# A change to a kernel

A Trainium2 kernel in raw Bass. Each change is traced through the code before it is run; then its result is given, and at the end why.

## The inputs

From the reference program:

~~~python
D_MODEL = 1024
BATCH = 1
SEQ = 512
DEPTH = 1
CONV_CH = D_MODEL
CONV_WIDTH = 31
N_HEADS = 16
HEAD_DIM = 64
ATTN_DIM = N_HEADS * HEAD_DIM
DILATION_GROUPS = ((128, 1), (512, 4), (2048, 16))
ATTN_BLOCK = 128
D_FF = 2816
FFN_CONV_WIDTH = 3
EPS = 1e-6
SPLITS = (2 * CONV_CH, 2 * CONV_CH + ATTN_DIM, 2 * CONV_CH + 2 * ATTN_DIM, 2 * CONV_CH + 3 * ATTN_DIM)
IN_COLS = 2 * CONV_CH + 3 * ATTN_DIM + 2 * D_MODEL
DEPTH_2 = 2
CHUNK = 64
Q_BLOCK = 128
N_MIXERS = 3
HEAD_DIM_2 = D_MODEL // N_HEADS
INNER = N_HEADS * HEAD_DIM_2
IDX_HEADS = 8
IDX_DIM = 64
TOPK_MAX = 256
DIFF_HEADS = N_HEADS // 2
DIFF_DIM = HEAD_DIM_2
ROPE_THETA = 10000.0
LN_EPS = 1e-5
RMS_EPS = 1e-5
ALPHA = (2.0 * DEPTH_2) ** 0.25
BETA = (8.0 * DEPTH_2) ** -0.25
A_IN = 4 * INNER + IDX_HEADS * IDX_DIM + IDX_HEADS + IDX_DIM
B_IN = 4 * INNER
C_IN = 4 * INNER
_drawn_inputs = setup_inputs
def setup_inputs(seed=0):
    out = dict(first_inputs(seed))
    for name, value in second_inputs(seed + 1).items():
        if name != "x":
            out[name + "_2"] = value
    return out
def setup_inputs(seed=0):
    import zlib
    import numpy as np
    out = dict(_drawn_inputs(seed))
    spreads = {}
    factors = {'gate_b': 8.0, 'conv_b': 3.847, 'q_norm_g': 3.914, 'k_norm_g': 3.407, 'ffn_conv_b': 3.867}
    for name, (base, spread) in spreads.items():
        noise = np.random.default_rng([zlib.crc32(name.encode()), seed]).standard_normal(out[name].shape)
        drawn = base * np.exp(spread * noise) if base else spread * noise
        out[name] = __import__('jax').numpy.asarray(drawn.astype(out[name].dtype))
    for name, factor in factors.items():
        out[name] = (out[name] * factor).astype(out[name].dtype)
    return out
~~~

## The kernel

This version passes the check below. Parts that the changes do not touch are left out, as marked.

~~~python
from contextlib import ExitStack
import concourse.bass as bass
import numpy as np
from concourse import mybir
ACT = mybir.ActivationFunctionType
ALU = mybir.AluOpType
AX = mybir.AxisListType
F32 = mybir.dt.float32
F32R = mybir.dt.float32r
S, D, KB, TB = 512, 1024, 8, 4
HEADS, HD = 16, 64
TAPS = 31
# ... lines 13 to 24 left out
GATES = tuple(range(8, 16)) + tuple(range(8))
SUM1_AFTER = 6
FRONT = lambda va1, tiles: (tiles("q", 0) + va1[:4] + tiles("k", 0) + va1[4:] + tiles("q", 1) + tiles("g", 0)
                            + tiles("k", 1) + tiles("g", 1) + tiles("g", 2) + tiles("g", 3) + tiles("q", 2)[:1])
G_SLOT = [0] * 11 + [1] + [2, 2, 2, 1]
QK_SLOT = [2] * 11 + [1] + [0] * 4
TURN_US = 2.5
# ... lines 32 to 37 stand in the diff
TILE_BANKS = {"a": (0, 1, 7), "b": (0, 1, 7)}
VECS = [("gate_b", 16), ("conv_w", 8 * TAPS), ("conv_b", 8), ("conv_g", 8), ("g2", 8),
        ("fw", 3 * 2 * NF), ("fb", 2 * NF), ("qg", 1), ("kg", 1)]
# ... lines 41 to 50 left out
TOK = {"q0": ("w_in", 2048), "k0": ("w_in", 3072), "v0": ("w_in", 4096),
       "q1": ("w_in", 2560), "k1": ("w_in", 3584), "v1": ("w_in", 4608),
       "qi": ("w_in_a", 4096), "va0": ("w_in_a", 2048), "va1": ("w_in_a", 2560),
# ... lines 54 to 82 left out
def weave_heads(h, chunks, prep=(), x="", heads=range(16)):
    n = len(chunks) // 2
    c, d = list(chunks[:n]), list(chunks[n:])
    S = [("S" + x, h, u) for u in range(3) if h in heads]
    T = [("T" + x, h - 1, u) for u in range(3) if h - 1 in heads]
    A = [("A" + x, h - 2) for _ in range(1) if h - 2 in heads]
    return S + list(prep[:1]) + c + A + T + list(prep[1:]) + d
def make_plan():
# ... lines 91 to 132 left out
    va0, va1 = wide("va0"), wide("va1")
# ... lines 134 to 157 left out
        at = 0
# ... lines 159 to 173 left out
PLAN = make_plan()
def tiles_in_order():
    seen = []
# ... lines 177 to 191 left out
        self.unit, self.col, self.cols, self.of, self.last, self.size = [], [], [], {}, {}, []
# ... lines 193 to 225 left out
W = Weights()
# ... lines 227 to 253 left out
        elif name in FEAT:
            key = x[:2]
        elif name in ("Pq", "Pk") and x[1] in (0, 4):
            bank[x] = 4 * (x[1] == 0) + "qk".index(name[1])
            continue
        elif name in ("sum", "park", "Pq", "Pk"):
# ... lines 260 to 285 left out
def conv_plan():
    end = PLAN.index(("sum", 1)) - 2
    first, second = PLAN.index(("q1", 0, 0, 4)), PLAN.index(("gate", GATES[0], 0))
    third = PLAN.index(("ao", 0, 0))
    at, n = {}, 0
# ... lines 291 to 299 left out
def square_plan():
    start, end, at = PLAN.index(("ao", 0, 0)), PLAN.index(("sum", 1)) - 1, {}
    done = {TAPS_IN_ORDER[n][0]: i for i in CONV_AT for n in CONV_AT[i] if TAPS_IN_ORDER[n][1] == 0}
    for t in range(8):
        i = max(done[t] + 1, start + t)
        while PLAN[i][0] not in FEAT and i < end:
# ... lines 306 to 309 left out
def turn_plan():
    us = lambda x: 2.7 if x[0] in FEAT or x[0] in TOK else 0.4 if x[0][0] in "ST" else 1.1
    at = {}
    for i, x in enumerate(PLAN):
        if x[0] in ("aq", "ak") and x[2] == 1:
            j, t = i + 1, 0.0
            while t < TURN_US or (PLAN[j - 1][0] != "Sa" and ("Sa", 0, 0) in PLAN[:i]) or PLAN[j][0] == "Sa":
                t += us(PLAN[j])
                j += 1
# ... lines 319 to 326 stand in the diff
        if x[0] in ("S", "Sa") and x[2] == 2:
            at[i + 1 + (PLAN[i + 1][0] in FEAT)] = x[:2]
    return at
NORMAL_AT = normal_plan()
def split_plan():
    at, queue = {}, []
    for i, x in enumerate(PLAN):
        queue += [k + NHL for k in W.freed.get(i, ()) if k + NHL < W.n]
        n = SPLIT_MAX if x[0] in TOK or x[0] in FEAT or i + 1 == len(PLAN) else 0
        at[i], queue = queue[:n], queue[n:]
    assert not queue
    return at
SPLIT_AT = split_plan()
def load_plan():
    at, last, later = {}, 0, 1
# ... lines 342 to 344 left out
        elif x[0] not in FEAT and x[0][0] not in "STAP":
# ... lines 346 to 351 left out
    at = {}
# ... lines 353 to 363 left out
    def tick(self, *steps):
        self.n += self.by
        for s in steps:
            self.value[s if isinstance(s, tuple) else (s,)] = self.n
        return self.sem, self.by
    def at(self, *step):
        return self.sem, self.value.get(step, -1)
# ... lines 371 to 373 left out
    def wait_ge(self, sem, value):
        if self.reached.get(sem.name, 0) < value:
            self.reached[sem.name] = value
            self.e.wait_ge(sem, value)
# ... lines 378 to 383 left out
def build_two_blocks(nc, wst, xt, vecs, idn, bias, rope, ropek, ropef, lnt, scratch, out):
    ctx = ExitStack()
    def place(name, addr, cols, dt=F32):
        hold = nc.sbuf_tensor("below_" + name, [128, addr // 4], F32)
        if addr:
            hold.__enter__()
        own = nc.sbuf_tensor(name, [128, cols], dt)
        t = own.__enter__()
        own.__exit__(None, None, None)
        if addr:
            hold.__exit__(None, None, None)
        return t
    def signal(name, by=1):
        return Signal(ctx.enter_context(nc.semaphore(name)), by)
# ... lines 398 to 404 stand in the diff
    RB = SM + 1024
    rstd_bc = place("rstd_bc", RB, 512)
    A0 = RB + 2048
# ... lines 408 to 414 left out
    AT = XA + 32768
    fresh = [place(f"fresh{i}", AT + 14336 * i, 512, F32R) for i in range(2)]
# ... lines 417 to 421 left out
    UA = PA + 10240
    utab = [place(f"u{i}", UA + 2048 * i, 512) for i in range(2)]
    R = UA + 5120
# ... lines 425 to 427 left out
    banks = [ctx.enter_context(nc.psum_tensor(f"bank{i}", [128, 512], F32)) for i in range(8)]
# ... lines 429 to 450 left out
    acth, actl = place("acth", R + 32768, 4096, F32R), place("actl", AT + 16384, 4096, F32R)
    AS = parts(acth, actl)
    x1 = place("x1", R, 4096)
    mh, ml = place("mh", R + 16384, 4096, F32R), place("ml", R + 49152, 4096, F32R)
# ... lines 455 to 460 left out
    cb = [[place(f"cb{i}{j}", AT + 2080 * 2 * NU + 2048 * (2 * i + j), 512) for j in range(2)] for i in range(NU)]
    ah = [place(f"ah{i}", R + 32768 + 4096 * i, 512, F32R) for i in range(NA)]
# ... lines 463 to 468 stand in the diff
    ropt = place("ropt", RB, 512)
    mtab = place("mtab", UA, 1280)
    ka, kswap = pbuf[1][:, 0:512], pbuf[1][:, 512:1024]
# ... lines 472 to 477 stand in the diff
    ogh, ogl = place("ogh", R, 4096, F32R), place("ogl", R + 16384, 4096, F32R)
    OG = parts(ogh, ogl)
    ropf = place("ropf", R + 43008, 1024)
    turn = [(sgb[7], ob[7]), (place("turn0", RB, 512), place("turn1", R + 47104, 512))]
    turnr = [place("turnr0", R + 30720, 512, F32R), place("turnr1", R + 47104, 512, F32R)]
    halves = {"Pq": fresh, "Pk": tmpr, "aq": [fresh[0], turnr[0]], "ak": [tmpr[1], turnr[1]],
# ... lines 484 to 489 stand in the diff
        return vec[:, VOFF[name] + i:VOFF[name] + i + 1]
    def sm(c, n=4):
# ... lines 492 to 497 left out
    A64, B64 = slice(0, 64), slice(64, 128)
# ... lines 499 to 507 left out
    AC = signal("s_scalar_done")
    DV = signal("s_vector_done")
    PL = signal("s_pool_done")
# ... lines 511 to 513 left out
    LVEC, LID, LSTRICT = signal("s_vec", 16), signal("s_id", 16), signal("s_strict", 16)
# ... lines 515 to 517 left out
    LQI = [signal(f"s_qi{p}", 16) for p in range(4)]
# ... lines 519 to 525 left out
    every = ([PJ, PH, WHI, WLO, WLP, AC, DV, PL, LVEC, LID, LSTRICT, LROPK, LROPT, LROPF] + LX + LW + LFIRST + LU + LX1
             + list(STACK.values()) + LQI + TURN + PARK + sum(LROW, []) + LGB + SX3 + sum(SOUT, []))
    alone = range(W.of["glug", 0][0], W.of["co", 0][0])
# ... lines 529 to 540 stand in the diff
        def feat(x, xs, bank):
            name, t, n = x
            k = W.of[x[:2]][n]
            nk, g = feat_source(name, t)[3] - feat_source(name, t)[2], 4 * n
            cnt = W.cols[k] // 128
            h, l = whi[k % NHL], wlo[k % NHL]
            w.wait_ge(*lo_of(k))
            for i in range(cnt):
                c = slice(128 * i, 128 * i + 128)
# ... lines 550 to 568 left out
        def free(b):
            for sem, value in held.get(b, ()):
                w.wait_ge(sem, value)
# ... lines 572 to 597 left out
        for step, x in enumerate(PLAN):
# ... lines 599 to 667 left out
            elif name == "sum":
# ... lines 669 to 672 left out
                w.wait_ge(*PL.at("const"))
# ... lines 674 to 684 left out
            elif name in ("Pq", "Pk"):
# ... lines 686 to 689 left out
                w.wait_ge(*LID.at(0))
# ... lines 691 to 696 left out
            elif name[0] == "S":
# ... lines 698 to 702 left out
                if name == "Sb":
                    w.wait_ge(*AC.at("strict"))
# ... lines 705 to 708 left out
            elif name[0] == "T":
                h, u = x[1:]
                b = BANK[x]
                free(b)
                w.wait_ge(*(AC if ("S" + name[1:], h) in scaled_on_act else DV).at("p" + name[1:], h))
                turned(part[h % 2] if name == "Tb" else pbuf[h % 2], u, banks[b]).then_inc(*PH.tick(x))
                held[b] = [DV.at("ptl" + name[1:], h, u)]
            elif name[0] == "A":
                h = x[1]
                free(6)
# ... lines 719 to 722 left out
                    V, hv = G[h // 8]["v"], h % 8
                else:
                    for tb in range(TB):
# ... lines 726 to 732 stand in the diff
                free(b)
                w.wait_ge(*DV.at("out", "down2", t))
                for tb in range(TB):
                    m = e.transpose(banks[b][:, 128 * tb:128 * tb + 128], x1[:, 512 * t + 128 * tb:512 * t + 128 * tb + 128],
                                    ident[:, :])
                m.then_inc(*PH.tick(x))
                held[b] = [AC.at("park", t)]
            elif name == "wi":
                b = BANK[x]
                free(b)
                w.wait_ge(*AC.at("wi"))
                for tb in range(TB):
                    m = e.transpose(banks[b][:, 32 * tb:32 * tb + 32], kswap[64:96, 128 * tb:128 * tb + 128], ident[64:96, 64:96])
                m.then_inc(*PH.tick(x))
# ... lines 747 to 759 stand in the diff
                i = 2 + (3 * h + 3 - b) % 4
                free(i)
                w.wait_ge(*LQI[h // 2].at(0))
                w.wait_ge(*DV.at("kil"))
                q = qi_stack[h // 2][h % 2][:, 128 * b:128 * b + 128]
                e.matmul(banks[i][:, 0:n], q, ki_hl[0][:, 0:n], start=True, stop=False)
                e.matmul(banks[i][:, 0:n], q, ki_hl[1][:, 0:n], start=False, stop=True).then_inc(*PH.tick(x))
                held[i] = [AC.at("rel", h, b)]
            elif name == "X":
                tb = x[1]
                for j in range(2):
                    b = BANK[f"oa{j}", tb]
                    free(b)
# ... lines 773 to 778 left out
    def scalar_program(e):
        w = Waits(e)
        def hi_piece(k):
# ... lines 782 to 788 left out
            e.activation(whi[k % NHL][:, 0:n], raw[u % NRAW][:, c:c + n], ACT.Copy).then_inc(*WHI.tick(k))
        def hi_pair(src, scale, dst, c=slice(0, S)):
            return e.activation(dst[:, c], src[:, c], ACT.Copy, scale=scale)
        for kb in range(KB):
            w.wait_ge(*LX[kb].at(0))
            e.activation(XS[kb][0], xr[kb][:, 0:S], ACT.Copy, scale=xr[kb][:, S:S + 1]).then_inc(*AC.tick(("xh", kb)))
# ... lines 795 to 799 left out
            if kb > 0:
                if kb > 3:
                    w.wait_ge(*DV.at("sqa", kb - 3))
                e.activation((sacc if kb == 1 else sq[(kb - 1) % 2])[:, :], xr[kb - 1][:, 0:S], ACT.Square).then_inc(
                    *AC.tick(("sq", kb - 1)))
        w.wait_ge(*DV.at("sqa", 5))
        e.activation(sq[1][:, :], xr[7][:, 0:S], ACT.Square).then_inc(*AC.tick(("sq", 7)))
# ... lines 807 to 812 left out
        def conv_out(t, n):
            w.wait_ge(*DV.at("tap", n))
            e.activation(cbuf[t][:, 30:542], conv_bank(t)[:, :], ACT.Copy).then_inc(*AC.tick(("conv", t)))
        def conv_square(t):
# ... lines 817 to 819 left out
            if t == 0:
                w.wait_ge(*PH.at("A", 15))
            e.activation((cacc if t == 0 else csq[t % 2])[:, :], cbuf[t][:, 30:542], ACT.Square).then_inc(*AC.tick(("csq", t)))
        def normalised_x(kb):
            w.wait_ge(*DV.at("xn", kb))
            w.wait_ge(*PJ.at("used", W.of["v0",][kb]))
            e.activation(XS[kb][0], xr[kb][:, 0:S], ACT.Copy).then_inc(*AC.tick(("xnh", kb)))
# ... lines 827 to 833 left out
        for step, x in enumerate(PLAN):
            name = x[0]
            if name in TOK and x[3] == KB:
# ... lines 837 to 839 left out
                if name[0] in "qk" and name != "qi":
                    g = G[int(name[1])]
                    n = tb + 4 * (name[0] == "k")
                    e.activation(g[name[0]][:, 512 * tb:512 * tb + 512], src[:, :], ACT.Copy).then_inc(*AC.tick(("qc", name, tb)))
# ... lines 844 to 846 left out
                elif name == "v0":
                    vh, _ = v_parts(G[0]["v"], tb)
                    w.wait_ge(*PL.at("rt"))
                    e.activation(vh, heads8(src[:, :]), ACT.Copy, scale=sm(RT)[:, tb:tb + 1]).then_inc(*AC.tick(("vh", name, tb)))
                elif name == "v1":
                    vh, _ = v_parts(G[1]["v"], tb)
                    e.activation(vh, heads8(src[:, :]), ACT.Copy).then_inc(*AC.tick(("vh", name, tb)))
                elif name[0] == "v":
# ... lines 855 to 857 left out
                    e.activation(vh, heads8(src[:, :]), ACT.Copy).then_inc(*AC.tick(("vh", name, tb)))
            elif name in FEAT and W.of[x[:2]][-1] in W.used_in(x):
# ... lines 860 to 874 left out
                elif name == "co":
# ... lines 876 to 878 left out
                    e.activation(MS[t][0], gb[(8 + t) % NGB][:, :], ACT.Copy, scale=0.5).then_inc(*AC.tick(("msh", t)))
                elif name == "wo":
# ... lines 881 to 884 left out
                    e.activation(XS[t][0], xt_, ACT.Copy, scale=col("g2", t)).then_inc(*AC.tick(("x1h", t)))
# ... lines 886 to 889 left out
                    if x != ("upv", 0, 1):
                        ffn_centre(t, int(name == "upg"))
                elif name == "down2":
# ... lines 893 to 898 stand in the diff
                    w.wait_ge(*DV.at("ka"))
                    e.activation(ki_hl[0][A64, :], ka[A64, :], ACT.Copy).then_inc(*AC.tick(("kih", 0)))
                    e.activation(ki_hl[0][B64, :], ka[A64, :], ACT.Copy).then_inc(*AC.tick(("kih", 1)))
                elif name in ("aq", "ak"):
                    n = 2 * t + (name == "ak")
                    f = turn[n % 2][0]
# ... lines 905 to 910 left out
                    else:
                        w.wait_ge(*DV.at("qis", 3))
                    e.activation(f[:, :], src[:, :], ACT.Copy).then_inc(*AC.tick(("turn", n)))
                elif name in ("ag", "bg"):
                    w.wait_ge(*PJ.at(name, t))
                    if name == "ag":
                        w.wait_ge(*(DV.at("out", "ag", t - 1) if t > 0 else DV.at("qis", 3)))
                        e.activation(tmp[0][:, :], src[:, :], ACT.Tanh, scale=0.5).then_inc(*AC.tick(("ag", t)))
                    else:
                        w.wait_ge(*PJ.at("oa1", 3))
                        e.activation(sgb[t][:, :], src[:, :], ACT.Sigmoid).then_inc(*AC.tick(("bg", t)))
                elif name in ("bq", "bk"):
# ... lines 923 to 926 left out
                    else:
                        w.wait_ge(*DV.at("ln0", TB - 1, 1))
# ... lines 929 to 939 stand in the diff
                if which == 1:
                    w.wait_ge(*PH.at("A", 15))
                e.activation((rstd_bc, rc_bc, rstd_bc)[which][:, :], banks[BANK["sum", which]][:, :], ACT.Copy).then_inc(
# ... lines 943 to 945 left out
                if which == 1:
                    for t in range(8):
# ... lines 948 to 953 left out
                        e.activation(AS[t][0], c, ACT.Copy).then_inc(*AC.tick(("ash", t)))
            elif name in ("Pq", "Pk"):
# ... lines 956 to 958 left out
                hi_pair(banks[BANK[x]], col("kg") if name == "Pk" else QGS, halves[name][0]).then_inc(
# ... lines 960 to 979 left out
            elif name[0] == "T":
                h, u = x[1:]
                a, z, js = TUNITS[u]
                w.wait_ge(*PH.at(*x))
                e.activation(pth[:, a:z], banks[BANK[x]][:, 0:z - a], ACT.Copy).then_inc(*AC.tick(("pth" + name[1:], h, u)))
# ... lines 985 to 991 stand in the diff
                if t >= 2:
                    w.wait_ge(*PARK[t - 2].at(0))
                e.activation(parked[t % 2][:, :], banks[BANK[x]][:, :], ACT.Copy).then_inc(*AC.tick(("park", t)))
# ... lines 995 to 1003 stand in the diff
                i = 3 * h + 3 - b
                w.wait_ge(*PH.at(*x))
# ... lines 1006 to 1010 left out
            elif name == "X":
                tb = x[1]
                for j in range(2):
                    hi = xh[:, 2048 * j:2048 * j + 2048].rearrange("p (k x) -> p k x", k=4)[:, :, 128 * tb:128 * tb + 128]
                    src = banks[BANK[f"oa{j}", tb]][:, :].rearrange("p (k x) -> p k x", k=4)
                    w.wait_ge(*PH.at("X", tb, j))
                    e.activation(hi, src, ACT.Copy).then_inc(*AC.tick(("x3h", tb, j)))
# ... lines 1018 to 1036 left out
            if PLAN[step - 1][0] == "upg" and PLAN[step - 1][2] == 1:
# ... lines 1038 to 1046 left out
                e.activation(ah[f % NA][:, :], v[:, :], ACT.Copy).then_inc(*AC.tick(("ah", f)))
            if step in TURN_HIGH_AT:
# ... lines 1049 to 1053 left out
                hi_pair(turn[n % 2][0], 1.0 if k else -HD ** -0.5, halves[("aq", "ak")[k]][0]).then_inc(*AC.tick((("aq", "ak")[k] + "h", p)))
            if x == ("A", 15):
                for p in range(8):
                    w.wait_ge(*DV.at("o", 2 * p + 1))
                    e.activation(OS[p][0], ofull[:, 512 * p:512 * p + 512], ACT.Copy).then_inc(*AC.tick(("osh", p)))
            for y in "ab":
                for p in CLOSE_HIGH[y].get(step, ()):
                    w.wait_ge(*(PL if closed_on_pool(p) else DV).at("closed" + y, p))
                    e.activation(OG[p][0], ob[p][:, :], ACT.Copy, scale=0.5 if y == "a" else 1.0).then_inc(*AC.tick(("ogh" + y, p)))
            for k in SPLIT_AT[step]:
                hi_piece(k)
    def vector_program(e):
        w = Waits(e)
        def lo_piece(k):
            u, c, n = W.unit[k], W.col[k], W.cols[k]
            w.wait_ge(*WHI.at(k))
            e.tensor_tensor(wlo[k % NHL][:, 0:n], raw[u % NRAW][:, c:c + n], whi[k % NHL][:, 0:n].bitcast(F32),
                            ALU.subtract).then_inc(*WLO.tick(k))
# ... lines 1072 to 1075 left out
        def lo_part(dst, src, hi, scale=None):
            if scale is None:
                return e.tensor_tensor(dst, src, hi.bitcast(F32), ALU.subtract)
            return e.scalar_tensor_tensor(out=dst, in0=src, scalar=scale, in1=hi.bitcast(F32), op0=ALU.mult, op1=ALU.subtract)
        def mean_square(bank, which):
            w.wait_ge(*PH.at("sum", which))
            e.tensor_scalar(sm(VAR), bank[:, 0:2 * TB:2], 1.0 / D, EPS, op0=ALU.mult, op1=ALU.add).then_inc(*DV.tick(("var", which)))
# ... lines 1083 to 1102 left out
        def head_scale(name, tb):
            n = tb + 4 * (name[0] == "k")
            st = STAT[n % 4]
            w.wait_ge(*PL.at("qpow", name, tb))
# ... lines 1107 to 1126 left out
        def conv_tap(n):
            t, k = TAPS_IN_ORDER[n]
            if k == 29:
                w.wait_ge(*AC.at("conv0", t))
                w.wait_ge(*PL.at("pad"))
# ... lines 1132 to 1134 left out
            e.scalar_tensor_tensor(out=acc, in0=cbuf[t][:, k:k + 512], scalar=col("conv_w", TAPS * t + k), in1=acc,
                                   op0=ALU.mult, op1=ALU.add).then_inc(*DV.tick(("tap", n)))
        def conv_add(t):
# ... lines 1138 to 1140 left out
            e.tensor_tensor(cacc[:, :], cacc[:, :], csq[t % 2][:, :], ALU.add).then_inc(
# ... lines 1142 to 1147 left out
        def ffn_taps(f, j):
            u, c, ch = ub[f % NU][j], cb[f % NU][j], NF * j + f
            w.wait_ge(*AC.at("fc", f, j))
            w.wait_ge(*PL.at("upad"))
            e.scalar_tensor_tensor(out=c[:, :], in0=u[:, 1:513], scalar=col("fw", 3 * ch + 1), in1=c[:, :],
                                   op0=ALU.mult, op1=ALU.add).then_inc(*DV.tick(("ftap1", f, j)))
            w.wait_ge(*DV.at("ftap1", f, j))
            e.scalar_tensor_tensor(out=c[:, :], in0=u[:, 0:512], scalar=col("fw", 3 * ch), in1=c[:, :],
                                   op0=ALU.mult, op1=ALU.add).then_inc(*DV.tick(("ftap", f, j)))
        def ffn_product(f):
# ... lines 1158 to 1162 left out
            lo_part(al[f % NA][:, :], v[:, :], ah[f % NA][:, :]).then_inc(*DV.tick(("al", f)))
        def top_k(j):
# ... lines 1165 to 1169 left out
            elif op == 0:
                if r == 0:
                    w.wait_ge(*PL.at("edge", b))
# ... lines 1173 to 1177 left out
                e.match_replace(out=wt[b], in_to_replace=best, in_values=wt[b], imm_value=MARK).then_inc(*DV.tick(("topk", j)))
        def rotate(n):
            g = turn[n % 2][1]
# ... lines 1181 to 1187 stand in the diff
        def layer_norm(layer, tb):
            s, row, gb = STAT[tb], rows[layer][tb], lnw[layer]
            w.wait_ge(*DV.at("stat", layer, tb, 1))
            e.bn_aggr(out=s[:, 12:14], in_=s[:, 0:12].rearrange("p (a x) -> p a x", a=2)).then_inc(*DV.tick(("aggr", layer, tb)))
            w.wait_ge(*DV.at("aggr", layer, tb))
            e.tensor_scalar(s[:, 14:15], s[:, 13:14], 1.0, LN_EPS, op0=ALU.mult, op1=ALU.add).then_inc(*DV.tick(("lnvar", layer, tb)))
# ... lines 1194 to 1198 left out
            w.wait_ge(*PL.at("lnpow", layer, tb))
            for j in range(2):
                y = row[:, 512 * j:512 * j + 512]
                w.wait_ge(*DV.at("centred", layer, tb, j))
                e.scalar_tensor_tensor(out=y, in0=y, scalar=s[:, 15:16], in1=gb[:, 1024 + 512 * j:1536 + 512 * j],
                                       op0=ALU.mult, op1=ALU.add).then_inc(*DV.tick((f"ln{layer}", tb, j)))
        for kb in range(KB):
# ... lines 1206 to 1213 left out
            lo_part(XS[kb][1], xr[kb][:, 0:S], XS[kb][0], xr[kb][:, S:S + 1]).then_inc(*DV.tick(("xl", kb)))
# ... lines 1215 to 1217 left out
            if kb > 1:
# ... lines 1219 to 1221 left out
                e.tensor_tensor(sacc[:, :], sacc[:, :], sq[(kb - 1) % 2][:, :], ALU.add).then_inc(*DV.tick(("sqa", kb - 1)))
        w.wait_ge(*AC.at("sq", 7))
        w.wait_ge(*DV.at("sqa", 6))
        e.tensor_tensor(sacc[:, :], sacc[:, :], sq[1][:, :], ALU.add).then_inc(*DV.tick(("sqa", 7), ("acc", 0)))
# ... lines 1226 to 1234 left out
        for step, x in enumerate(PLAN):
# ... lines 1236 to 1242 left out
            if name == "qi" and ended:
# ... lines 1244 to 1253 left out
                e.tensor_tensor(d, d, m, ALU.add).then_inc(*DV.tick(("qis", tb)))
            elif name in ("oa0", "oa1", "ob0", "ob1") and ended:
                layer, c, tb = "ab".index(name[1]), int(name[2]), x[1]
                half = rows[layer][tb][:, 512 * c:512 * c + 512]
                w.wait_ge(*LROW[layer][tb].at(0))
                e.scalar_tensor_tensor(out=half, in0=half, scalar=ALPHA, in1=src[:, :], op0=ALU.mult, op1=ALU.add).then_inc(
                    *DV.tick(("row", name, tb)))
                w.wait_ge(*DV.at("row", name, tb))
                e.bn_stats(out=STAT[tb][:, 6 * c:6 * c + 6], in_=half).then_inc(*DV.tick(("stat", layer, tb, c)))
# ... lines 1263 to 1359 left out
            if ended and name in ("v0", "v1"):
# ... lines 1361 to 1363 left out
                lo_part(vl, heads8(src[:, :]), vh, sm(RT)[:, tb:tb + 1] if name == "v0" else None).then_inc(
                    *DV.tick(("vl", name, tb)))
            elif ended and name in ("va0", "va1", "vb0", "vb1"):
# ... lines 1367 to 1369 left out
                lo_part(vl, heads8(src[:, :]), vh).then_inc(*DV.tick(("vl", name, tb)))
            elif name == "co" and ended:
                t = x[1]
                w.wait_ge(*AC.at("msh", t))
                lo_part(MS[t][1], gb[(8 + t) % NGB][:, :], MS[t][0], 0.5).then_inc(*DV.tick(("msl", t)))
            elif name == "wo" and ended:
                t = x[1]
                w.wait_ge(*AC.at("x1h", t))
                lo_part(XS[t][1], x1[:, 512 * t:512 * t + 512], XS[t][0], col("g2", t)).then_inc(*DV.tick(("x1l", t)))
                if t > 0:
# ... lines 1380 to 1382 left out
                    e.tensor_tensor(sacc2[:, :], sacc2[:, :], sqb[t % 2][:, :], ALU.add).then_inc(
                        *DV.tick(("sqa2", t), *([("acc", 2)] if t == 7 else [])))
            elif name == "down2" and ended:
                t = x[1]
                w.wait_ge(*AC.at("x2h", t))
                lo_part(XS[t][1], x1[:, 512 * t:512 * t + 512], XS[t][0]).then_inc(*DV.tick(("x2l", t)))
# ... lines 1389 to 1395 left out
            elif name == "ag" and ended:
                t = x[1]
                w.wait_ge(*AC.at("ag", t))
                e.scalar_tensor_tensor(out=sgb[t][:, :], in0=tmp[0][:, :], scalar=1.0, in1=src[:, :],
                                       op0=ALU.add, op1=ALU.mult).then_inc(*DV.tick(("out", name, t)))
# ... lines 1401 to 1404 left out
            elif name in ("bq", "bk") and ended:
                t = x[1]
                w.wait_ge(*AC.at(name + "h", t))
                if name == "bq":
                    lo_part(halves[name][1][:, :], src[:, :], halves[name][0][:, :], HD ** -0.5).then_inc(*DV.tick((name + "l", t)))
                else:
                    lo_part(halves[name][1][:, :], src[:, :], halves[name][0][:, :]).then_inc(*DV.tick((name + "l", t)))
            elif name in ("Pq", "Pk"):
                p = x[1]
                w.wait_ge(*AC.at(name + "h", p))
                lo_part(halves[name][1][:, :], banks[BANK[x]][:, :], halves[name][0][:, :],
                        QGS if name == "Pq" else col("kg")).then_inc(*DV.tick((name + "l", p)))
# ... lines 1417 to 1423 stand in the diff
                weight = WI[:, 8 * b + h:8 * b + h + 1]
                w.wait_ge(*AC.at("rel", h, b))
                w.wait_ge(*DV.at("wi"))
                if h == 0:
                    e.tensor_scalar(wt[b], rel[i % 3][:, 0:n], weight, None, op0=ALU.mult).then_inc(*DV.tick(("score", i)))
                else:
                    w.wait_ge(*DV.at("score", i - 3))
                    e.scalar_tensor_tensor(out=wt[b], in0=rel[i % 3][:, 0:n], scalar=weight, in1=wt[b],
                                           op0=ALU.mult, op1=ALU.add).then_inc(*DV.tick(("score", i)))
            elif name == "X":
                tb = x[1]
                for j in range(2):
                    hi, lo = (y[:, 2048 * j:2048 * j + 2048].rearrange("p (k x) -> p k x", k=4)[:, :, 128 * tb:128 * tb + 128]
                              for y in (xh, xl))
                    w.wait_ge(*AC.at("x3h", tb, j))
                    lo_part(lo, banks[BANK[f"oa{j}", tb]][:, :].rearrange("p (k x) -> p k x", k=4), hi).then_inc(
                        *DV.tick(("x3l", tb, j)))
            elif name == "spread" and x[1] == 1:
                w.wait_ge(*AC.at("bc", 1))
                for t in range(8):
# ... lines 1444 to 1446 left out
                    if t > 0:
                        w.wait_ge(*AC.at("ash", t - 1))
                        lo_part(AS[t - 1][1], cbuf[t - 1][:, 30:542], AS[t - 1][0]).then_inc(*DV.tick(("asl", t - 1)))
                w.wait_ge(*AC.at("ash", 7))
                lo_part(AS[7][1], cbuf[7][:, 30:542], AS[7][0]).then_inc(*DV.tick(("asl", 7)))
            elif name[0] == "T":
                h, u = x[1:]
# ... lines 1454 to 1460 stand in the diff
                e.tensor_tensor(y, banks[6][A64, :], y, ALU.add).then_inc(*DV.tick(("o" + name[1:], h)))
            if x in (("v0", 3, 0, 4), ("v0", 3, 4, 8)):
                for kb in range(x[2], x[3]):
                    w.wait_ge(*AC.at("xnh", kb))
                    lo_part(XS[kb][1], xr[kb][:, 0:S], XS[kb][0]).then_inc(*DV.tick(("xnl", kb)))
            if PLAN[step - 1][0] == "Sb":
                h, u = PLAN[step - 1][1:]
# ... lines 1468 to 1480 left out
            if PLAN[step - 1][0] == "upg" and PLAN[step - 1][2] == 1:
                ffn_product(PLAN[step - 1][1])
            if step in TURN_LOW_AT:
                n = TURN_LOW_AT[step]
                p = n // 2
                if n % 2 == 0:
                    w.wait_ge(*AC.at("aqh", p))
                    lo_part(halves["aq"][1][:, :], turn[0][0][:, :], halves["aq"][0][:, :], -HD ** -0.5).then_inc(*DV.tick(("aql", p)))
                else:
                    w.wait_ge(*AC.at("akh", p))
# ... lines 1491 to 1496 stand in the diff
                    lo_part(OS[p][1], ofull[:, 512 * p:512 * p + 512], OS[p][0]).then_inc(*DV.tick(("osl", p)))
            for t in SQUARE_AT.get(step, ()):
                if t > 0:
                    conv_add(t)
            for y in "ab":
                for p in CLOSE_LOW[y].get(step, ()):
                    w.wait_ge(*AC.at("ogh" + y, p))
# ... lines 1504 to 1510 stand in the diff
        w = Waits(e)
        def lo_piece(k):
            u, c, n = W.unit[k], W.col[k], W.cols[k]
            w.wait_ge(*WHI.at(k))
            e.tensor_tensor(wlo[k % NHL][:, 0:n], raw[u % NRAW][:, c:c + n], whi[k % NHL][:, 0:n].bitcast(F32),
                            ALU.subtract).then_inc(*WLP.tick(k))
        def power(dst, src, half):
            return e.tensor_tensor(dst, src, half, ALU.pow)
        e.memset(ones[:, :], 1.0)
        e.memset(small[:, 0:16], -0.5).then_inc(*PL.tick(("const",)))
        w.wait_ge(*PL.at("const"))
        for k in range(NHL):
            if on_pool(k):
                lo_piece(k)
# ... lines 1525 to 1530 stand in the diff
                which = x[1]
                w.wait_ge(*DV.at("var", which))
                power(sm((RT, RC, RC)[which]), sm(VAR), small[:, 0:TB]).then_inc(
                    *PL.tick(("rstd", which), *([("rt",)] if which == 0 else [])))
                if which == 0:
                    for tb in range(TB):
                        w.wait_ge(*DV.at("qmean", "q0", tb))
                        power(STAT[tb][:, 16:24], STAT[tb][:, 8:16], NHALF).then_inc(*PL.tick(("qpow", "q0", tb)))
            elif name == "spread" and x[1] == 2:
# ... lines 1540 to 1543 left out
                m.then_inc(*PL.tick(("upad",)))
            elif name in ("k0", "q1", "k1") and x[3] == KB:
                tb = x[1]
                w.wait_ge(*DV.at("qmean", name, tb))
                power(STAT[tb][:, 16:24], STAT[tb][:, 8:16], NHALF).then_inc(*PL.tick(("qpow", name, tb)))
            elif x == ("S", 0, 0):
# ... lines 1550 to 1552 left out
                m.then_inc(*PL.tick(("pad",)))
            elif x == ("Qi", 0):
                w.wait_ge(*PH.at(*x))
                e.memset(wt[0], 0.0).then_inc(*PL.tick(("zero",)))
                w.wait_ge(*PL.at("zero"))
                e.memset(wt[0][0:64, 64:128], BIG).then_inc(*PL.tick(("mask0",)))
            elif name == "I" and x[1] == IDX - 1:
                b = x[2]
                w.wait_ge(*DV.at("score", 3 * x[1] + 3 - b))
                e.memset(wt[b][0:64, 128 * b + 64:128 * b + 128], -BIG).then_inc(*PL.tick(("edge", b)))
            elif name in ("oa1", "ob1") and x[3] == KB:
                layer, tb = "ab".index(name[1]), x[1]
# ... lines 1565 to 1570 stand in the diff
                w.wait_ge(*TURN[n % 2].at(n))
                w.wait_ge(*LROPF.at(0))
                e.tensor_tensor(f[:, :], f[:, :], ropf[:, 0:512], ALU.mult).then_inc(*PL.tick(("rotated", n)))
# ... lines 1574 to 1580 stand in the diff
        w = Waits(e)
        def weights(u):
            if u < len(W.size) and u > 0:
                n = W.size[u]
                e.dma_start(raw[u % NRAW][:, 0:n], wst[u, :, 0:n]).then_inc(*LW[u % NRAW].tick(u))
        def weights_after(k):
            u = W.unit[k]
            if W.last[u] == k and u + NRAW < len(W.size):
                for j in range(k + 1):
                    if W.unit[j] == u:
                        w.wait_ge(*lo_of(j))
                weights(u + NRAW)
        def crossed(sources, pair, sem, key, c=slice(0, S)):
            for dst, to, at, src in sources:
                e.dma_start(pair[dst][to, c].bitcast(F32), src[at, c].bitcast(F32)).then_inc(*sem.tick(key))
        def stack_free(tag, p):
            if tag == "":
                if p > 0:
                    w.wait_ge(*PH.at("S", 2 * p - 1, 2))
            elif p > 1:
                w.wait_ge(*PH.at("S" + tag, 2 * p - 3, 2))
        def table(h):
            e.dma_start(utab[h % 2][:, :], bias[h]).then_inc(*LU[h % 2].tick(h))
        def stack_q(tag, ev, p, pair, slot):
            hi, lo = halves[ev + "q"]
# ... lines 1606 to 1610 left out
        def stack_k(tag, ev, p, pair, slot):
            hi, lo = halves[ev + "k"]
# ... lines 1613 to 1625 left out
        e.dma_start(ident[:, :], idn[:, 0:128]).then_inc(*LID.tick(0))
        e.dma_start(strict[:, :], idn[:, 128:256]).then_inc(*LSTRICT.tick(0))
# ... lines 1628 to 1631 left out
        for step, x in enumerate(PLAN):
# ... lines 1633 to 1645 left out
            elif x == ("co", 0, 0):
                w.wait_ge(*PJ.at("ao", 7))
                for kb in range(KB):
                    e.dma_start(x1[:, 512 * kb:512 * kb + 512], xt[kb, :, 0:S]).then_inc(*LX1[kb].tick(0))
# ... lines 1650 to 1655 left out
            elif name == "park":
                t = x[1]
                w.wait_ge(*AC.at("park", t))
                e.dma_start(scratch[:, :, 128 * t:128 * t + 128].rearrange("a p x -> p a x"),
# ... lines 1660 to 1669 stand in the diff
                n = 2 * x[1] + (name == "ak")
                f, g = turn[n % 2]
                w.wait_ge(*AC.at("turn", n))
# ... lines 1673 to 1676 left out
            elif name == "bq" and x[2] == 1:
# ... lines 1678 to 1789 left out
~~~

## The check

Each version is built for the chip and then run in the instruction-level simulator with its race detector on. The run must end, and the outputs must be finite and agree with the reference within bounds. A version can fail by a data race, a semaphore race, a deadlock, NaN or inf, wrong values, a read of memory that it has not written, or a refusal by the build. The simulator fills memory that was never written with NaN and refuses most reads of bytes that still belong to an earlier tile.

## Change 1, to the kernel above

~~~diff
--- before.py
+++ after.py
@@ -32,6 +32,7 @@
 TOPK_EACH = 4
 SPLIT_MAX = 2
 PQ0, PK0, PQ4, PK4 = 2, 4, 3, 5
+SUM_ON_POOL = {"": (), "a": (), "b": range(14)}
 B_SLOT = [3] * 10 + [2] * 6
 LOAD_LATER = {"": 4, "a": 1, "b": 1}
 SCORE_BANKS = {"": ((4, 2, 3), (4, 2, 3)), "a": ((2, 3, 4, 5), (2, 3, 4, 5)), "b": ((2, 3, 4, 5), (2, 3, 4, 5))}
@@ -319,8 +320,9 @@
             at[j] = 2 * x[1] + (x[0] == "ak")
     return at
 TURN_AT = turn_plan()
-TURN_HIGH_AT = {i + 1: n for i, n in TURN_AT.items()}
-TURN_LOW_AT = {i + 2: n for i, n in TURN_AT.items()}
+TURN_SUM_AT = {i + int(n < 4): n for i, n in TURN_AT.items()}
+TURN_HIGH_AT = {i + 1: n for i, n in TURN_SUM_AT.items()}
+TURN_LOW_AT = {i + 2: n for i, n in TURN_SUM_AT.items()}
 def normal_plan():
     at = {}
     for i, x in enumerate(PLAN):
@@ -398,7 +400,6 @@
     ident = place("ident", 0, 128)
     strict = place("strict", 512, 128)
     ones = place("ones", 1024, 128)
-    ident_r, strict_r = place("ident_r", 1024, 128, F32R), place("strict_r", 512, 128, F32R)
     vec = place("vec", 1536, NVEC)
     SM = 1536 + 4 * NVEC + 32 - (4 * NVEC) % 32
     small = place("small", SM, 256)
@@ -463,6 +464,7 @@
     al = [place(f"al{i}", R + 32768 + 4096 * i + 2048, 512, F32R) for i in range(NA)]
     parked = [place(f"park{i}", R + 73728 + 2048 * i, 512) for i in range(2)]
     qis = place("qis", R, 2048)
+    qi_half = [fresh, [place(f"qih{j}", R + 32768 + 2048 * j, 512, F32R) for j in range(2)]]
     qi_stack = [[place(f"qi{p}{j}", R + 8192 + 4096 * p + 2048 * j, 512, F32R) for j in range(2)] for p in range(4)]
     ki_hl = [place(f"ki{j}", R + 24576 + 2048 * j, 512, F32R) for j in range(2)]
     ropk = place("ropk", R + 28672, 1024)
@@ -472,6 +474,7 @@
     rel = [pbuf[0][:, 0:512], pbuf[0][:, 512:1024], kswap]
     wt = {b: mtab[:, OB[b]:OB[b] + 128 * (b + 1)] for b in range(4)}
     vb = [place(f"vb{i}", R + 49152 + 16384 * i, 4096, F32R) for i in range(2)]
+    ident_r, strict_r = place("ident_r", R + 81920, 128, F32R), place("strict_r", 512, 128, F32R)
     pairs = [stacks, [place(f"stack2{i}", R + 32768 + 2048 * i, 512, F32R) for i in range(5)] + [fresh[1]]]
     sgb = [place(f"sgb{p}", R + 2048 * p, 512) for p in range(8)]
     ob = [place(f"ob{p}", R + 16384 + 2048 * p, 512) for p in range(8)]
@@ -484,6 +487,7 @@
               "bq": [fresh[0], place("rbr", RB, 512, F32R)], "bk": tmpr}
     lnw = [place(f"lnw{i}", AT, 2048) for i in range(2)]
     rows = [[place(f"rows{n}{i}", AT + 8192 + 4096 * i, 1024) for i in range(TB)] for n in range(2)]
+    second = place("second", 1024, 512)
     stick = [pbuf[0], mtab]
     part = [pbuf[1], place("part1", R + 43008, 1280)]
     def col(name, i=0):
@@ -529,12 +533,12 @@
     scaled_on_act = [("S", h) for h in range(8)]
     conv_bank = lambda t: banks[(5, 7)[t % 2]]
     first_xn = ("glug", 0, 0), ("glug", 0, 1)
-    selecting = range(W.of["va1",][0], W.of["vb1",][7] + 1)
-    on_pool = lambda k: k in alone or k in selecting or k % 3 == 2
+    on_pool = lambda k: k in alone or k >= W.of["va1",][0] or k % 3 == 2
     lo_of = lambda k: (WLP if on_pool(k) else WLO).at(k)
     def head_out(name, h):
         o = ofull[:, 512 * (h // 2):512 * (h // 2) + 512] if len(name) == 1 else ob[h // 2]
         return o[64 * (h % 2):64 * (h % 2) + 64, :]
+    sum_of = lambda x, h: (PL if h in SUM_ON_POOL[x] else DV).at("o" + x, h)
     def tensor_program(e):
         w = Waits(e)
         held = {}
@@ -726,7 +730,7 @@
                         w.wait_ge(*DV.at("vl", f"v{name[1]}{h // 8}", tb))
                     V, hv = vb[h // 8], h % 8
                 applied(V, hv).then_inc(*PH.tick(x))
-                held[6] = [DV.at("o" + name[1:], h)]
+                held[6] = [AC.at("half" + name[1:], h) if h in SUM_ON_POOL[name[1:]] else DV.at("o" + name[1:], h)]
             elif name == "park":
                 t = x[1]
                 b = BANK[x]
@@ -747,13 +751,13 @@
                 held[b] = [DV.at("wi")]
             elif name == "Qi":
                 p = x[1]
-                free(5)
+                free(5 - p)
                 for tb in range(1, TB):
                     w.wait_ge(*DV.at("qis", tb))
                     c = 512 * tb + 128 * p
-                    m = e.transpose(banks[5][:, 128 * tb:128 * tb + 128], qis[:, c:c + 128], ident[:, :])
+                    m = e.transpose(banks[5 - p][:, 128 * tb:128 * tb + 128], qis[:, c:c + 128], ident[:, :])
                 m.then_inc(*PH.tick(x))
-                held[5] = [DV.at("qil", p)]
+                held[5 - p] = [DV.at("qil", p)]
             elif name == "I":
                 h, b = x[1:]
                 n = 128 * (b + 1)
@@ -893,6 +897,11 @@
                     w.wait_ge(*DV.at("out", name, t))
                     w.wait_ge(*PJ.at("upg", NF - 1))
                     e.activation(XS[t][0], x1[:, 512 * t:512 * t + 512], ACT.Copy).then_inc(*AC.tick(("x2h", t)))
+                    if t == 0:
+                        w.wait_ge(*LID.at(0))
+                        w.wait_ge(*LSTRICT.at(0))
+                        e.activation(ident_r[:, :], ident[:, :], ACT.Copy)
+                        e.activation(strict_r[:, :], strict[:, :], ACT.Copy).then_inc(*AC.tick(("strict",)))
                 elif name == "idx":
                     w.wait_ge(*PJ.at("idx", 0))
                     e.activation(kswap[64:96, :], src[64:96, :], ACT.Copy).then_inc(*AC.tick(("wi",)))
@@ -929,11 +938,6 @@
                         w.wait_ge(*SX3[TB - 1].at(0))
                         w.wait_ge(*PH.at("X", TB - 1, 1))
                     hi_pair(src, 1.0 if k else HD ** -0.5, halves[name][0]).then_inc(*AC.tick((name + "h", t)))
-                    if x == ("bq", 1, 1):
-                        w.wait_ge(*LID.at(0))
-                        w.wait_ge(*LSTRICT.at(0))
-                        e.activation(ident_r[:, :], ident[:, :], ACT.Copy)
-                        e.activation(strict_r[:, :], strict[:, :], ACT.Copy).then_inc(*AC.tick(("strict",)))
             elif name == "spread":
                 which = x[1]
                 w.wait_ge(*PH.at(*x))
@@ -985,7 +989,13 @@
             elif name[0] == "A":
                 h = x[1]
                 w.wait_ge(*PH.at(*x))
-                e.activation(head_out(name, h), banks[6][64:128, :], ACT.Copy).then_inc(*AC.tick(("half" + name[1:], h)))
+                if h in SUM_ON_POOL[name[1:]]:
+                    if h >= 2:
+                        w.wait_ge(*sum_of(name[1:], h - 2))
+                    e.activation(second[64 * (h % 2):64 * (h % 2) + 64, :], banks[6][B64, :], ACT.Copy)
+                    e.activation(head_out(name, h), banks[6][A64, :], ACT.Copy).then_inc(*AC.tick(("half" + name[1:], h)))
+                else:
+                    e.activation(head_out(name, h), banks[6][B64, :], ACT.Copy).then_inc(*AC.tick(("half" + name[1:], h)))
             elif name == "park":
                 t = x[1]
                 w.wait_ge(*PH.at(*x))
@@ -995,9 +1005,9 @@
             elif name == "Qi":
                 p = x[1]
                 w.wait_ge(*PH.at(*x))
-                if p > 0:
-                    w.wait_ge(*LQI[p - 1].at(0))
-                hi_pair(banks[5], 1.0, fresh[0], slice(128, S)).then_inc(*AC.tick(("qih", p)))
+                if p > 1:
+                    w.wait_ge(*LQI[p - 2].at(0))
+                hi_pair(banks[5 - p], 1.0, qi_half[p % 2][0], slice(128, S)).then_inc(*AC.tick(("qih", p)))
             elif name == "I":
                 h, b = x[1:]
                 n = 128 * (b + 1)
@@ -1181,7 +1191,8 @@
             w.wait_ge(*TURN[n % 2].at(n))
             w.wait_ge(*LROPF.at(0))
             e.tensor_tensor(g[:, :], g[:, :], ropf[:, 512:1024], ALU.mult).then_inc(*DV.tick(("rotated", n)))
-            f = turn[n % 2][0]
+        def rotate_sum(n):
+            f, g = turn[n % 2]
             w.wait_ge(*PL.at("rotated", n))
             w.wait_ge(*DV.at("rotated", n))
             e.tensor_tensor(f[:, :], f[:, :], g[:, :], ALU.add).then_inc(*DV.tick(("turned", n)))
@@ -1417,7 +1428,8 @@
             elif name == "Qi":
                 p = x[1]
                 w.wait_ge(*AC.at("qih", p))
-                lo_part(fresh[1][:, 128:S], banks[5][:, 128:S], fresh[0][:, 128:S]).then_inc(*DV.tick(("qil", p)))
+                hi, lo = qi_half[p % 2]
+                lo_part(lo[:, 128:S], banks[5 - p][:, 128:S], hi[:, 128:S]).then_inc(*DV.tick(("qil", p)))
             elif name == "I":
                 h, b = x[1:]
                 n, i = 128 * (b + 1), 3 * h + 3 - b
@@ -1454,7 +1466,7 @@
                 a, z, _ = TUNITS[u]
                 w.wait_ge(*AC.at("pth" + name[1:], h, u))
                 lo_part(ptl[:, a:z], banks[BANK[x]][:, 0:z - a], pth[:, a:z]).then_inc(*DV.tick(("ptl" + name[1:], h, u)))
-            elif name[0] == "A":
+            elif name[0] == "A" and x[1] not in SUM_ON_POOL[name[1:]]:
                 h = x[1]
                 y = head_out(name, h)
                 w.wait_ge(*AC.at("half" + name[1:], h))
@@ -1491,6 +1503,8 @@
                     lo_part(halves["ak"][1][:, :], turn[1][0][:, :], halves["ak"][0][:, :]).then_inc(*DV.tick(("akl", p)))
             if step in TURN_AT:
                 rotate(TURN_AT[step])
+            if step in TURN_SUM_AT:
+                rotate_sum(TURN_SUM_AT[step])
             if x == ("A", 15):
                 for p in range(8):
                     w.wait_ge(*AC.at("osh", p))
@@ -1504,7 +1518,7 @@
                     lo_part(OG[p][1], ob[p][:, :], OG[p][0], 0.5 if y == "a" else None).then_inc(*DV.tick(("og" + y, p)))
                 for p in CLOSE[y].get(step, ()):
                     if not closed_on_pool(p):
-                        w.wait_ge(*DV.at("o" + y, 2 * p + 1))
+                        w.wait_ge(*sum_of(y, 2 * p + 1))
                         w.wait_ge(*DV.at("out", y + "g", p))
                         e.tensor_tensor(ob[p][:, :], ob[p][:, :], sgb[p][:, :], ALU.mult).then_inc(*DV.tick(("closed" + y, p)))
     def pool_program(e):
@@ -1525,6 +1539,9 @@
         for step, x in enumerate(PLAN):
             name = x[0]
             for k in SPLIT_AT.get(step - 1, ()):
+                if on_pool(k) and PLAN[step - 1][0] != "oa1":
+                    lo_piece(k)
+            for k in SPLIT_AT[step] if name == "oa1" else ():
                 if on_pool(k):
                     lo_piece(k)
             if name == "sum":
@@ -1565,6 +1582,11 @@
                 s = STAT[tb]
                 w.wait_ge(*DV.at("lnvar", layer, tb))
                 power(s[:, 15:16], s[:, 14:15], small[:, 0:1]).then_inc(*PL.tick(("lnpow", layer, tb)))
+            elif name[0] == "A" and x[1] in SUM_ON_POOL[name[1:]]:
+                h = x[1]
+                y = head_out(name, h)
+                w.wait_ge(*AC.at("half" + name[1:], h))
+                e.tensor_tensor(y, y, second[64 * (h % 2):64 * (h % 2) + 64, :], ALU.add).then_inc(*PL.tick(("o" + name[1:], h)))
             if step in TURN_AT:
                 n = TURN_AT[step]
                 f = turn[n % 2][0]
@@ -1574,7 +1596,7 @@
             for y in "ab":
                 for p in CLOSE[y].get(step, ()):
                     if closed_on_pool(p):
-                        w.wait_ge(*DV.at("o" + y, 2 * p + 1))
+                        w.wait_ge(*sum_of(y, 2 * p + 1))
                         w.wait_ge(*DV.at("out", y + "g", p))
                         e.tensor_tensor(ob[p][:, :], ob[p][:, :], sgb[p][:, :], ALU.mult).then_inc(*PL.tick(("closed" + y, p)))
     def sync_program(e):
@@ -1660,10 +1682,11 @@
                             parked[t % 2][:, :].rearrange("p (a x) -> p a x", a=TB)).then_inc(*PARK[t].tick(0))
             elif name == "Qi":
                 p = x[1]
+                hi, lo = qi_half[p % 2]
                 w.wait_ge(*AC.at("qih", p))
-                crossed(((0, A64, A64, fresh[0]), (1, B64, B64, fresh[0])), qi_stack[p], LQI[p], 0, slice(128, S))
+                crossed(((0, A64, A64, hi), (1, B64, B64, hi)), qi_stack[p], LQI[p], 0, slice(128, S))
                 w.wait_ge(*DV.at("qil", p))
-                crossed(((0, B64, A64, fresh[1]), (1, A64, B64, fresh[1])), qi_stack[p], LQI[p], 0, slice(128, S))
+                crossed(((0, B64, A64, lo), (1, A64, B64, lo)), qi_stack[p], LQI[p], 0, slice(128, S))
                 if p == 3:
                     e.dma_start(ropf[:, :], ropef).then_inc(*LROPF.tick(0))
             elif name in ("aq", "ak") and x[2] == 1:
~~~

### Trace

1. The hunks in order.
- `SUM_ON_POOL`: heads 0..13 of group "b" are summed on GpSimd.
- `TURN_SUM_AT`: the sum, high and low steps of turns 0..3 move one plan step later.
- `ident_r` moves from byte 1024 to R+81920; `strict_r` stays at 512.
- `qi_half`: `fresh` for even p, new `qih0/1` at R+32768..R+36863 for odd p.
- `second`: new, 512 fp32 columns at byte 1024.
- `on_pool`: every k from `va1` onward.
- `sum_of`, `held[6]`: PL "ob" and AC "halfb" ticks for pool heads.
- Tensor, scalar, vector and sync `Qi`: bank `5 - p`, `qi_half[p % 2]`, wait `LQI[p - 2]`.
- The `ident_r`/`strict_r` copies move from ("bq",1,1) to `down2`, t = 0.
- Scalar `A`: two copies out of bank 6 for pool heads.
- `rotate` splits into `rotate` and `rotate_sum`.
- Vector `A` skips pool heads; both closes wait on `sum_of`.
- Pool: lo pieces of `oa1` steps come one step earlier; new add on `second`.

2. What lies under `second`? It covers bytes 1024..3071 of each partition: `ones` (1024..1535) and `vec` from 1536. The `VECS` offsets are gate_b 0..15, conv_w 16..263, conv_b 264..271, conv_g 272..279, g2 280..287, fw from 288. With D_FF 2816, NF is 22, so fw has 132 columns (288..419), fb 420..463, qg 464, kg 465. NVEC is 466 by this count, 1864 bytes, so `vec` ends at 3400 and SM = 1536+1864+32-8 = 3424. `second` overlaps vec columns 0..383 and stops short of `small`. Writes to it begin at ("Ab",0). The readers of those columns (`conv_tap`, `x1h`, `ffn_taps` among them) and of `ones` (the `sum` matmuls among them) belong to the first block, and `Ab` depends on them through `down2`, the second block's projections and `PH.at(*x)`. No later printed reader of these columns exists.

3. Scalar `A` for pool heads. h = 0 writes `second[0:64]` from `banks[6][B64]` and `ob[0][0:64]` from `banks[6][A64]`; the tick is on the second copy. The Trainium skill, "PSUM — Partial Sum Buffer", states that the ScalarE queue is strict FIFO; the two copies write different tiles and read one bank from one engine. h = 2 waits on PL ("ob",0) before rewriting `second[0:64]`; h = 13 waits on ("ob",11) for `second[64:128]`. h = 14, 15 take the old path and leave `second` alone. Bank 6 has only ScalarE as reader for pool heads, so `held[6]` on "halfb" covers both reads.

4. Pool add: `y` and `second[64*(h%2):...]` are both SBUF and start on the same partition, 0 or 64. It waits on AC "halfb". The sum y = A64 + B64 equals the old one. The pool close waits on `sum_of(y, 2p+1)`, a PL value, which covers the earlier PL tick for 2p. For p = 7 both heads are DVE heads. No pair mixes engines, since 14 is even.

5. `Qi` banks: p = 0..3 use banks 5, 4, 3, 2, each behind `free(5 - p)` and released by `held[5 - p]` on DV "qil", which follows AC "qih". The `I` steps use banks 2 + (..)%4 and call `free(i)`, so they see these holds. `free` only covers readers entered in `held`; the `BANK` lines are left out.

6. `qi_half` reuse. p = 2 rewrites `fresh[0]` after `LQI[0]`, which counts four DMAs of 16 to 64; `fresh[1]` is rewritten by VectorE after "qih" 2, so behind the same wait. p = 3 waits on `LQI[1]` likewise. For p = 1 the first write lands on R+32768, which holds `ah[0]` and `al[0]` (R+32768 and R+34816), read by the down projection. `Qi` follows `qis`, which follows the `qi` projection of `x2`, the output of `down2`; that chain orders it.

7. Who writes R+32768 after `Qi`? `pairs[1]` places `stack20..stack24` at R+32768+2048i, so `stack20` and `stack21` are exactly `qih0` and `qih1`. The four `crossed` DMAs of p = 3 read those bytes. The stack DMAs come from `stack_q`/`stack_k` on the same SP queue. The Trainium skill, "DMA: Bandwidth & Descriptors", says that sharing a queue does not replace the completion semaphore. An indirect order exists if the stack DMA waits on "aqh", whose chain passes scalar `w.wait_ge(*DV.at("qis", 3))` and TensorE. TensorE waits on `LQI[3]` only at `I` with h = 6. `stack_free` has no wait for p ≤ 1 of tag "a". In `FRONT` the first tiles of q and k come at the very start, with the second pair soon after. Whether the `I` steps precede them, and which pair index uses `pairs[1]`, is in lines left out, so this stays open.

8. The removed wait. Scalar formerly waited on `LQI[2]` at p = 3; it now stops at `LQI[1]`. The DMAs of p = 2 read `fresh[0]` and `fresh[1]`, and `halves["aq"][0]` is `fresh[0]`, written by `hi_pair` at `TURN_HIGH_AT`. The old code had the same exposure against p = 3's DMAs, so some cover for `LQI[3]` existed by then. TensorE's waits at `I` run h = 0..7 and reach `LQI[2]` (h = 4) before `LQI[3]`. If that chain is the cover, it also closes step 7, because every stack DMA follows an "aqh"/"akh" tick.

9. The moved constants. `ident` and `strict` are behind `LID` and `LSTRICT`; the reader `Sb` keeps `AC.at("strict")`, now ticked earlier in the plan. `strict_r` overwrites `strict` in place; other readers of `strict` are not printed. `ident_r` takes R+81920..R+82431, directly after `vb[1]` (R+65536+16384) and past `parked[1]` (ends R+77824). The value of R cannot be counted from the printed lines, so the total cannot be formed; the growth is at most 512 bytes. At `down2` t = 0 these bytes may still be under first-block tiles in left-out lines, and a later tile could cover them before `Sb`; neither is shown.

10. Delayed `rotate_sum`, n < 4. VectorE runs `rotate(n)` at step i and the sum at i+1, waiting on PL and DV "rotated". `turn[n % 2]` is rewritten by AC ("turn", n+2) behind waits left out. The high step at i+2 comes after "turned" in plan order, so no cycle forms unless turn n+2 ends at or before that step on ScalarE and waits on a tick emitted after it. `turnr1` aliases `turn1`, still written after the sum has read it.

11. `on_pool` widening. Each piece is emitted once: at step s for `oa1`, else at s+1. For an `oa1` step the pieces wait on `WHI`, ticked at the end of scalar's step s, ahead of `lnpow`; the `oa1` branches printed for ScalarE hold no wait on `lnpow`. Pieces of the final plan step would be dropped, but `W.freed` yields none near the end once k + NHL ≥ W.n. k stays ascending on WLP.

12. Weighing. No printed line gives a certain fault. The riskiest new access is the overlay of `qih0/1` on `stack20/21`, with `second` next; the latter is closed by `w.wait_ge(*sum_of(name[1:], h - 2))`, the former only by the `LQI[h // 2]` chain of step 8. A race there, at `ident_r` or in the delayed turns remains possible. The forecast is a pass.

Verdict before the run: it passes the check (chance of passing: 62 in 100).

### Result

The version failed with a data race.

~~~text
RaceCondition: Serialization hazard (Pool instruction with Q7 core 4 reading SBUF partitions 64-79 then Pool instruction with Q7 core 0 reading SBUF partitions 64-79): the earlier instruction is Pool instruction #358 and engine Pool is only synchronized with Pool instructions through #351 when the current instruction issues; two Q7 cores both reading, or both writing, the same 16 SBUF partitions at the same time can corrupt data and hang the Pool engine (seen on trn2 hardware). Make the Pool engine wait for the earlier instruction's completion before it issues the current one.
Earlier instruction:
I-14995 :  PL TensorTensor wait:S[s_weight_hi]>=426 out=[dt.float32r@wlo1_set:[[512, 128], [1, 512]]] in=[dt.float32@raw2_set+512:[[1024, 128], [1, 512]], dt.float32@whi1_set:[[512, 128], [1, 512]]] op=AluOpType.subtract  update:S[s_weight_lo_pool]++1
Current instruction:
I-14997 :  PL TensorTensor wait:S[s_scalar_done]>=691 out=[dt.float32@ob0_set+32768:[[512, 64], [1, 512]]] in=[dt.float32@ob0_set+32768:[[512, 64], [1, 512]], dt.float32@second_set+32768:[[512, 64], [1, 512]]] op=AluOpType.add  update:S[s_pool_done]++1
~~~

## Trying a fix

In the message, #358 is `wlo1` = `raw2` - `whi1`, a `lo_piece` on 128 partitions, where core 4 reads 64-79. The current instruction is the new add on `ob0` and `second`, whose offset 32768 is 64 rows of 512, so h = 1. Q7 cores count from the operand's start partition, so core 0 reads 64-79 there. Its wait, `s_scalar_done` >= 691, leaves Pool known only through #351. The change's half-height Pool add sets this off at every odd head, and a full-width instruction after the add meets the reverse hazard. A repair can keep each core on its own partitions or put waits on both sides. One add per pair over all 128 partitions does the former. It waits for the odd half, which follows the even one on ScalarE, and ticks both heads. No other printed Pool operand starts at partition 64.

~~~diff
--- before.py
+++ after.py
@@ -1583,9 +1583,10 @@
                 w.wait_ge(*DV.at("lnvar", layer, tb))
                 power(s[:, 15:16], s[:, 14:15], small[:, 0:1]).then_inc(*PL.tick(("lnpow", layer, tb)))
-            elif name[0] == "A" and x[1] in SUM_ON_POOL[name[1:]]:
+            elif name[0] == "A" and x[1] in SUM_ON_POOL[name[1:]] and x[1] % 2 == 1:
                 h = x[1]
-                y = head_out(name, h)
+                y = ob[h // 2]
                 w.wait_ge(*AC.at("half" + name[1:], h))
-                e.tensor_tensor(y, y, second[64 * (h % 2):64 * (h % 2) + 64, :], ALU.add).then_inc(*PL.tick(("o" + name[1:], h)))
+                e.tensor_tensor(y[:, :], y[:, :], second[:, :], ALU.add).then_inc(
+                    *PL.tick(("o" + name[1:], h - 1), ("o" + name[1:], h)))
             if step in TURN_AT:
                 n = TURN_AT[step]
~~~

Every operand of the new add starts at partition 0, so core k stays on partitions 16k to 16k+15 before, in and after it. Heads 0 to 13 make seven whole pairs. ScalarE at head 2p+2 now waits for the add behind half 2p+1, which it has already issued, so no cycle should form. The closes already wait for the odd head. The remaining risk is an older fault in the overlays, the `Qi` stacks or the delayed turns that this message hid. Chance of passing: 77 in 100.

The patched version passed the check.

The run confirms that one add per pair from partition 0 clears this hazard and that the shared tick serves ScalarE's `h - 2` waits without a deadlock; the patched version was not run on a chip. It cures the fault. The message shows the hazard at head 1 alone: whether it also arises at every other odd head, or in reverse behind the add, depends on plan lines left out, and the printed closes wait for the add and so do not meet the reverse hazard. The patch gives up an overlap: the even head's sum no longer starts before the odd half is copied, and ScalarE's copies of the next even head wait for both.

## Why change 1 failed

The rule that decides comes from the message: two Q7 cores must not both read, or both write, the same 16 partitions at one time, even on unrelated tiles. Before the change every printed Pool operand started at partition 0, so each core kept to its own partitions without a wait. The Trainium skill, "GPSIMD Engine Reference", agrees that consecutive Pool instructions are no barrier between cores.

The trace in hindsight. Step 4 went wrong. It noted that both operands "start on the same partition, 0 or 64" and closed on that, checking only the wait on ScalarE, the sum and the closes. It never looked at the add's Pool neighbours, although the printed `pool_program` emits `lo_piece(k)` at the top of the same loop, ticking `WLP`, and the add has no `WLP` wait.

Step 11 checked `lo_piece` for emission count, order and deadlock only. Step 12 called `second` "closed by" the `h - 2` wait, which orders ScalarE's rewrite and is absent for h = 1. It also ranked the overlay of `qih0/1` on `stack20/21` as the riskiest access and forecast a pass.

The address sums of steps 2, 6, 7 and 9 recount correctly. The patch does not touch the lines behind the open doubts about `qih0/1`, `ident_r` and the delayed turns, and the simulator raised none of them in the patched version.

To carry over. When a change gives a GpSimd compute instruction an operand that starts at another partition than those of other GpSimd instructions, such as 64 rather than 0, list the earlier ones that no wait yet shows to be complete, and the later ones that can issue before it is complete. If two such instructions read, or both write, the same 16 partitions through different cores, even on unrelated tiles, the later one must be ordered after the earlier one's completion, by its own wait, through a chain of waits or by an explicit drain.
